# A change to a kernel

A Trainium2 kernel in raw Bass. Each change is traced through the code before it is run; then its result is given, and at the end why.

## The inputs

From the reference program:

~~~python
D_MODEL = 1024
BATCH = 1
SEQ = 512
DEPTH = 1
DEC_BATCH = 8
DEC_SEQ = 8
PAST_LEN = 4096
PAGE_SIZE = 128
D_CONV = D_MODEL // 2
CONV_W = 31
N_HEADS = 4
HEAD_DIM = D_MODEL // N_HEADS
D_MLSTM = N_HEADS * HEAD_DIM
D_FF = -(-8 * D_MODEL // (3 * 256)) * 256
CHUNK = 64
EPS = 1e-6
D_IN = 2 * D_CONV + 4 * D_MLSTM + 2 * N_HEADS + 2 * D_MODEL
kernel_name = "hybrid_conformer_mlstm_decode_step"
_drawn_inputs = setup_inputs
def setup_inputs(seed: int = 0) -> dict:
    key = jax.random.key(seed)
    ks = jax.random.split(key, 24)
    f32 = jnp.float32
    nrm = lambda k, shape, s: jax.random.normal(k, shape, f32) * s
    f_off = 2 * D_CONV + 4 * D_MLSTM + N_HEADS
    b_in = nrm(ks[5], (DEPTH, D_IN), 0.02)
    b_in = b_in.at[:, f_off:f_off + N_HEADS].add(3.0)
    return {
        "x_prompt": nrm(ks[0], (BATCH, SEQ, D_MODEL), 1.0),
        "x_sample": nrm(ks[1], (DEC_BATCH, DEC_SEQ, D_MODEL), 1.0),
        "cache_conv": nrm(ks[2], (DEPTH, DEC_BATCH, CONV_W - 1, D_CONV), 0.5),
        "state_mlstm_C": nrm(ks[3], (DEPTH, DEC_BATCH, N_HEADS, HEAD_DIM, HEAD_DIM), 0.05),
        "state_mlstm_n": nrm(ks[4], (DEPTH, DEC_BATCH, N_HEADS, HEAD_DIM), 0.1),
        "state_mlstm_m": nrm(ks[6], (DEPTH, DEC_BATCH, N_HEADS), 0.5),
        "g_mix_norm": 1.0 + nrm(ks[7], (DEPTH, D_MODEL), 0.02),
        "w_in": nrm(ks[8], (DEPTH, D_MODEL, D_IN), D_MODEL ** -0.5),
        "b_in": b_in,
        "w_dwconv": nrm(ks[9], (DEPTH, CONV_W, D_CONV), CONV_W ** -0.5),
        "b_dwconv": nrm(ks[10], (DEPTH, D_CONV), 0.02),
        "g_conv_norm": 1.0 + nrm(ks[11], (DEPTH, D_CONV), 0.02),
        "b_conv_norm": nrm(ks[12], (DEPTH, D_CONV), 0.02),
        "w_conv_out": nrm(ks[13], (DEPTH, D_CONV, D_MODEL), D_CONV ** -0.5),
        "g_mlstm_norm": 1.0 + nrm(ks[14], (DEPTH, D_MLSTM), 0.02),
        "w_out": nrm(ks[15], (DEPTH, D_MODEL, D_MODEL), D_MODEL ** -0.5),
        "g_ffn_norm": 1.0 + nrm(ks[16], (DEPTH, D_MODEL), 0.02),
        "w_ffn_in": nrm(ks[17], (DEPTH, D_MODEL, 2 * D_FF), D_MODEL ** -0.5),
        "w_ffn_out": nrm(ks[18], (DEPTH, D_FF, D_MODEL), D_FF ** -0.5),
        "g_final": 1.0 + nrm(ks[19], (D_MODEL,), 0.02),
    }
def setup_inputs(seed=0):
    import zlib
    import numpy as np
    out = dict(_drawn_inputs(seed))
    spreads = {}
    factors = {'b_dwconv': 4.055,
     'g_conv_norm': 6.853,
     'b_conv_norm': 8.0,
     'g_mlstm_norm': 8.0,
     'g_ffn_norm': 4.145,
     'g_final': 2.835}
    for name, (base, spread) in spreads.items():
        noise = np.random.default_rng([zlib.crc32(name.encode()), seed]).standard_normal(out[name].shape)
        drawn = base * np.exp(spread * noise) if base else spread * noise
        out[name] = __import__('jax').numpy.asarray(drawn.astype(out[name].dtype))
    for name, factor in factors.items():
        out[name] = (out[name] * factor).astype(out[name].dtype)
    return out
~~~

## The kernel

This version passes the check below. Parts that the changes do not touch are left out, as marked.

~~~python
from contextlib import ExitStack
import numpy as np
import concourse.bass as bass
from concourse import mybir
F32 = mybir.dt.float32
F32R = mybir.dt.float32r
ALU = mybir.AluOpType
ACT = mybir.ActivationFunctionType
P = 128
D = 1024
KT = D // P
TP, TS = 512, 64
T = TP + TS
HALF = T // 2
SB, SL = 8, 8
SG = SB // 2
GT = SG * SL
RING = 3
NH, HD = 4, 256
VE = HD + 1
NB = TP // P
DC = 512
CT = DC // P
CW = 31
PAST = CW - 1
FF = 2816
FT = FF // P
GROUPS = (8, 8, 6)
EPS = 1e-6
BIG = 1e30
U_A = 0
N_A = 2 * CT
U_B = U_A + N_A
PER_HEAD = 10
U_GA = U_B + NH * PER_HEAD
U_CO = U_GA + KT
N_CO = KT // 2
U_O = U_CO + N_CO
U_FF = U_O + KT
U_E, U_F, Q_E = [], [], []
# ... lines 41 to 47 left out
NU = _u
V_BIAS = 0
V_GMIX = U_CO
V_GFFN = V_GMIX + KT
V_GFIN = V_GFFN + KT
V_GMN = V_GFIN + KT
V_GCN = V_GMN + KT
V_BCN = V_GCN + CT
V_BDW = V_BCN + CT
V_WDW = V_BDW + CT
NV = V_WDW + CT * CW
I_G = 0
I_EM = 5
I_WS = 10
I_OFF = 15
I_WI = 21
NI = 22
OFF = {}
# ... lines 66 to 68 left out
S_USE, T_USE, I_USE, K_USE, PV_USE, CP_USE, CS_USE, N_USE, HT_USE = 0, 5, 10, 11, 13, 18, 20, 28, 29
USES = 32
READER = ["dve"] * 5 + ["act"] * 5 + ["act"] + ["act"] * 2 + ["act"] * 5 + ["act"] * 2 + ["dve"] * 8 + ["dve"] + ["dve"] * 3
ACT_USES, DVE_USES = READER.count("act"), READER.count("dve")
W_OFF = [0, 512, 896, 1152, 1280]
W_COLS = 1280 + TS
Y_POOL = 3
SQ1 = KT // 2 + 1
START = 1
C_B = START + N_A // 2
C_GA = C_B + NH * PER_HEAD // 2
C_CO = C_GA + KT // 2
C_O = C_CO + N_CO // 2
C2_HEADS, C3_HEADS = 4, 3
C2_CO, C3_CO = C2_HEADS + 1, C3_HEADS + 1
C2_NORM = C2_CO + N_CO // 2
C_E, C_F = [], []
_c, _c2, _c3 = C_O + 4, C2_NORM + 1, C3_CO + N_CO // 2
for _g in GROUPS:
    C_E.append((_c, _c, _c2, _c3))
    C_F.append(_c + _g // 2)
    _c, _c2, _c3 = _c + _g // 2 + 4, _c2 + _g // 2, _c3 + _g // 2
C2_END = _c2
POOL_SET = 17
DVE_HEAD_STEPS = 89
CONV_TAPS = (3, 4, 4, 4, 4, 4, 4, 4, 0, 0)
class Tally:
    def __init__(self, eng, sem):
        self.eng, self.sem, self.n, self.turn = eng, sem, 0, 0
    def on(self, ins):
        ins.then_inc(self.sem, 1)
        self.n += 1
    def settle(self, back=0):
        self.eng.wait_ge(self.sem, self.turn + (self.n - back))
    def loop(self, i, per):
        self.start, self.per, self.turn = self.n, per, i * per
    def end(self, iters):
        assert self.n - self.start == self.per, f"per iteration: {self.n - self.start}, not {self.per}"
        self.n, self.turn = self.start + iters * self.per, 0
def build(nc, xT, vecs, gate_w, gate_b, cache, w_cgcv, w_head, w_ga, w_co, w_o, w_fi, w_fo0, w_fo1, w_fo2,
          st_c, st_n, st_m, y, conv_p, conv_s, cn_p, m_p, c_s, n_s, m_s):
    with ExitStack() as ctx:
        place = [-(-nc.sbuf_base // 32) * 32]
        def sb(name, cols, dt=F32, parts=P):
            shape = [parts] + (list(cols) if isinstance(cols, (list, tuple)) else [cols])
            t = nc.alloc_sbuf_tensor_at(name, shape, dt, offset=place[0])
            place[0] += -(-4 * int(np.prod(shape[1:])) // 32) * 32
            return t
        def sem(name):
            return ctx.enter_context(nc.semaphore(name))
        x_base = place[0]
        x = sb("x", [KT, T])
        h_hi = sb("h_hi", [KT, T], F32R)
# ... lines 122 to 130 left out
        tmp = sb("tmp", [2, T])
        hf_base = place[0]
        hf = sb("hf", [2, T])
        acc = sb("acc", T)
        rs = sb("rs", T)
        merged_base = place[0]
        merged = sb("merged", [KT, T])
        conv = sb("conv", [CT, T])
        ident = sb("ident", P)
        xg_hi = nc.alloc_sbuf_tensor_at("xg_hi", [P, KT, T], F32R, offset=merged_base)
        pool_base = place[0]
        a_p = sb("a_p", [CT, PAST + TP])
        a_s = sb("a_s", [CT, SB, PAST + SL])
# ... lines 144 to 153 left out
        smask = sb("smask", TS)
        head_base = place[0]
        gw = sb("gw", [KT, 2 * NH])
        gstat = sb("gstat", [KT, P], F32R)
# ... lines 158 to 163 left out
        ft = sb("ft", T, parts=NH)
        seg = sb("seg", T, parts=NH)
        lfm = sb("lfm", T, parts=NH)
        lim = sb("lim", T, parts=NH)
        mrow = sb("mrow", T, parts=NH)
        nrow = sb("nrow", T, parts=NH)
        rows = sb("rows", NI * P, parts=NH)
        t8 = sb("t8", SB, parts=NH)
        mend = sb("mend", SB, parts=NH)
        drow = sb("drow", SB, parts=NH)
        sel = sb("sel", [NH, P], parts=NH)
        xg_lo = sb("xg_lo", [KT, T], F32R)
        assert place[0] <= nc.sbuf_usable_end
        place[0] = head_base
        qkv = sb("qkv", [3, 2, T])
        qk_flat = qkv[:, :, :, :].rearrange("p a b n -> p (a b n)")
        wvn = qk_flat[:, 0:NB * VE].rearrange("p (s v) -> p s v", s=NB)
        wvs = nc.alloc_sbuf_tensor_at("wvs", [P, SB, HD], F32R, offset=head_base + 4 * 2 * T)
        kvn = sb("kvn", [5, 2 * HD + 1])
        num = sb("num", [5, VE])
        wts = sb("wts", W_COLS)
        mdiag = sb("mdiag", [NB, P])
        msamp = sb("msamp", TS)
        cs = sb("cs", [SB, 2, HD])
        cp = sb("cp", [2, VE])
        cs_lo = sb("cs_lo", [RING, 2 * HD], F32R)
        stats = sb("stats", [5, 6])
        mv = sb("mv", [5, 2])
        small = sb("small", [4, 5])
        nq8 = sb("nq8", SB)
        nq1 = sb("nq1", 1)
        assert place[0] <= nc.sbuf_usable_end, place[0]
        place[0] = x_base
        qm = sb("qm", [2, SB * (2 * TS + SL)], F32R)
        cs_hi = sb("cs_hi", [RING, 2 * HD], F32R)
        inter = sb("inter", HD + SB)
        inter_lo = sb("inter_lo", HD)
        assert place[0] <= x_base + 4 * KT * T
        kv_hi = nc.alloc_sbuf_tensor_at("kv_hi", [P, 2 * HD], F32R, offset=hf_base)
        kv_lo = nc.alloc_sbuf_tensor_at("kv_lo", [P, 2 * HD], F32R, offset=hf_base + 4 * 2 * HD)
        stk = nc.alloc_sbuf_tensor_at("stk", [P, 2, 2 * HD], F32R, offset=hf_base + 4 * 2 * T)
        place[0] = pool_base
        ga = sb("ga", [KT, T])
        place[0] = head_base
        c_hi = sb("c_hi", [CT, T], F32R)
        c_lo = sb("c_lo", [CT, T], F32R)
        m_hi = sb("m_hi", [KT, T], F32R)
        m_lo = sb("m_lo", [KT, T], F32R)
        assert place[0] <= nc.sbuf_usable_end, place[0]
        place[0] = pool_base
        hid_hi = sb("hid_hi", [8, T], F32R)
        hid_lo = sb("hid_lo", [8, T], F32R)
        assert place[0] <= head_base + 2 * CT * T * 4
        ps = ctx.enter_context(nc.psum_tensor("ps", [P, 8, 512], F32))
        def slot(s):
            return ps[:, 2 * s:2 * s + 2, 0:HALF]
        def bank(k):
            return ps[:, 4 + k % 4, :]
        def halves(t, j):
            if isinstance(j, int):
                return t[:, j, :].rearrange("p (b n) -> p b n", b=2)
            return t[:, bass.ds(j, 1), :].rearrange("p o (b n) -> p (o b) n", b=2)
        def flat(t):
            return t[:, :].rearrange("p (b n) -> p b n", b=2)
        def row(t, j):
            if isinstance(j, int):
                return t[:, j, :]
            return t[:, bass.ds(j, 1), :].rearrange("p o n -> p (o n)")
        def vcol(c, parts=P):
            return vec[0:parts, c:c + 1] if isinstance(c, int) else vec[0:parts, bass.ds(c, 1)]
# ... lines 234 to 243 left out
        masks_ready = sem("masks_ready")
        head_bufs_set = sem("head_bufs_set")
        hi_ready = sem("hi_ready")
        lo_ready = sem("lo_ready")
# ... lines 248 to 265 left out
        fabs_ready = sem("fabs_ready")
        ln_ready = sem("ln_ready")
        mrow_ready = sem("mrow_ready")
        exps_in = sem("exp_rows_ready")
        exps_out = sem("exps_done")
        turned = sem("cols_turned")
        negm_spread = sem("negm_spread")
        mdiag_ready = sem("mdiag_ready")
        w_ready = sem("w_ready")
        qm_ready = sem("qm_ready")
        gb_used = sem("gb_used")
        attn_ready = sem("attn_ready")
        act_read = sem("bank_read_by_act")
        dve_read = sem("bank_read_by_dve")
        wv_ready = sem("wv_ready")
        place_ready = sem("placement_ready")
        kvsplit_ready = sem("samples_kv_split")
        wvs_ready = sem("wvs_ready")
        cshi_ready = sem("old_state_hi_ready")
        cslo_ready = sem("old_state_lo_ready")
        old_used = sem("old_state_used")
        x_reloaded = sem("x_reloaded")
        inter_ready = sem("inter_lo_ready")
        hm_ready = sem("hm_ready")
        rs_ready = sem("rs_ready")
        hvar_ready = sem("hvar_ready")
        hdev_ready = sem("hdev_ready")
        cp_stored = sem("cp_stored")
        cp_free = sem("cp_free")
        cs_stored = sem("cs_stored")
        out_stored = sem("out_stored")
        csum_ready = sem("csum_ready")
        cstat_done = sem("cstat_done")
        cdev_ready = sem("cdev_ready")
        csq_ready = sem("csq_ready")
        csq_added = sem("csq_added")
        cnorm_ready = sem("cnorm_ready")
# ... lines 303 to 323 left out
        def _(sp):
            for s in (slot_read[0], slot_read[1], act_read, dve_read, gb_used, hidlo_ready, cp_free):
                sp.sem_inc(s, START)
            sp.dma_start(vec[:, :], vecs).then_inc(vec_loaded, 16)
            sp.dma_start(gw[:, :, :], gate_w).then_inc(gw_loaded, 16)
# ... lines 329 to 337 left out
            def loads(base, w, count, cols=KT * P, first=0):
                with sp.Fori(first, count // 2) as i:
                    for s in range(2):
                        sp.wait_ge(lo_ready, i * 2 + (base + s - 1))
                        sp.dma_start(raw[:, s, 0:cols], w[bass.ds(i * 2 + s, 1)].rearrange("o p n -> (o p) n"))\
                          .then_inc(raw_loaded[s], 16)
# ... lines 344 to 364 left out
        def _(pool):
# ... lines 366 to 402 left out
                               base=0, pattern=[[-SL, SB], [0, SL]], channel_multiplier=1).then_inc(masks_ready, 1)
            pool.affine_select(out=onehot[:, :], in_=onehot[:, :], compare_op=ALU.is_ge, fill=0.0,
                               base=SL - 1, pattern=[[SL, SB]], channel_multiplier=-1).then_inc(masks_ready, 1)
            for k in range(KT):
                pool.wait_ge(hhi_ready, k + 1)
                pool.tensor_tensor(h_lo[:, k, :], hf[:, k % 2, :], h_hi[:, k, :].bitcast(F32), ALU.subtract)\
                    .then_inc(hlo_ready, 1)
            pool.wait_ge(mrow_ready, 1)
            pool.dma_start(m_p, mrow[:, TP - 1:TP]).then_inc(out_stored, 16)
            pool.wait_ge(exps_in, 1)
            pool.dma_start(m_s, mend[:, :]).then_inc(out_stored, 16)
            pool.wait_ge(out_stored, 32)
            pool.wait_ge(slot_read[2], C2_HEADS)
            pool.wait_ge(slot_read[3], C3_HEADS)
            pool.wait_ge(unit_done, N_A)
            pool.wait_ge(hf_ready, KT)
            pool.memset(qm[:, :, :].rearrange("p k n -> p (k n)").bitcast(F32), 0.0).then_inc(head_bufs_set, 1)
            pool.memset(num[:, 4, :], 0.0).then_inc(head_bufs_set, 1)
            pool.memset(kvn[:, :, 2 * HD:2 * HD + 1], 1.0).then_inc(head_bufs_set, 1)
            pool.dma_start(cs[:, :, :, :], st_c[0]).then_inc(cs_loaded, 16)
            pool.wait_ge(a_ready, 2 * CT)
            pool.dma_start(conv_p, a_p[:, :, TP:TP + PAST]).then_inc(out_stored, 16)
            pool.wait_ge(cache_loaded, 16)
            pool.dma_start(conv_s, a_s[:, :, :, SL:SL + PAST]).then_inc(out_stored, 16)
            def states(h, last=False):
                for b in range(SB):
                    pool.wait_ge(cshi_ready, h * SB + (b + 1))
                    pool.tensor_tensor(cs_lo[:, b % RING, :], cs[:, b, :, :].rearrange("p k v -> p (k v)"),
                                       cs_hi[:, b % RING, :].bitcast(F32), ALU.subtract).then_inc(cslo_ready, 1)
                for g in range(2):
                    pool.wait_ge(act_read, h * ACT_USES + (START + READER[:K_USE + g].count("act") + 1))
                    pool.tensor_tensor(wvs[0:3 * GT, g * SG:g * SG + SG, :],
                                       stk[0:3 * GT, g, HD:2 * HD].bitcast(F32).unsqueeze(1)
                                       .broadcast_to([3 * GT, SG, HD]),
                                       oh96[0:3 * GT, :].unsqueeze(2).broadcast_to([3 * GT, SG, HD]), ALU.mult)\
                        .then_inc(wvs_ready, 1)
                pool.wait_ge(act_read, h * ACT_USES + (START + ACT_USES))
                pool.dma_start(cn_p[bass.ds(h, 1)].rearrange("o p k v -> (o p) k v"), cp[:, :, :])\
                    .then_inc(cp_stored, 16)
                pool.wait_ge(dve_read, h * DVE_USES + (START + 13))
                pool.dma_start(c_s[bass.ds(h, 1)].rearrange("o p b k v -> (o p) b k v"), cs[:, :, :, :])\
                    .then_inc(cs_stored, 16)
# ... lines 445 to 452 left out
            states(NH - 1, last=True)
            pool.wait_ge(dve_read, START + NH * DVE_USES)
            pool.dma_start(n_s, nnew[:, :, :, :]).then_inc(out_stored, 16)
            for j in range(CT):
                pool.wait_ge(chi_ready, j + 1)
                pool.tensor_tensor(c_lo[:, j, :], conv[:, j, :], c_hi[:, j, :].bitcast(F32), ALU.subtract)\
                    .then_inc(clo_ready, 1)
            pool.wait_ge(cp_stored, 16 * NH)
            pool.wait_ge(out_stored, 16 * 5)
            with pool.Fori(0, KT) as j:
                pool.wait_ge(mhi_ready, j + 1)
                pool.tensor_tensor(row(m_lo, j), row(merged, j), row(m_hi, j).bitcast(F32), ALU.subtract)\
                    .then_inc(mlo_ready, 1)
            pool.wait_ge(rs_ready, 3)
            for g, n in enumerate(GROUPS):
                with pool.Fori(0, n // 2) as i:
                    for s in range(2):
# ... lines 470 to 472 left out
                        pool.tensor_tensor(row(hid_lo, i * 2 + s), hf[:, s, :], row(hid_hi, i * 2 + s).bitcast(F32),
                                           ALU.subtract).then_inc(hidlo_ready, 1)
            pool.wait_ge(xfin_ready, KT)
            for b in range(2):
# ... lines 477 to 485 left out
        def _(act):
            steps = Tally(act, act_step)
            def split_hi(pair, s, first=False):
                act.wait_ge(raw_loaded[s], pair * 16 + 16)
                if not first:
                    act.wait_ge(unit_done, pair * 2 + (s - 1))
                act.activation(w_hi[:, s, :], raw[:, s, :], ACT.Copy).then_inc(hi_ready, 1)
            act.wait_ge(consts_ready, 3)
            steps.on(act.activation(warm[:, :], eps[:, :], ACT.Copy))
            act.wait_ge(vec_loaded, 16)
            for k in range(KT):
                act.wait_ge(x_loaded[k], 16)
                act.activation(xg_hi[:, k, :], x[:, k, :], ACT.Copy, scale=vcol(V_GMIX + k)).then_inc(xghi_ready, 1)
                if k >= 2:
                    act.wait_ge(sq_added_odd if k % 2 else sq_added, k // 2)
# ... lines 501 to 510 left out
            def deviation(s, done_sem, n):
                act.wait_ge(done_sem, n)
                act.activation(flat(rs), slot(s), ACT.Sqrt, bias=eps[:, :]).then_inc(slot_read[s], 1)
            def norm_hi(k):
                act.wait_ge(hf_ready, k + 1)
                act.activation(h_hi[:, k, :], hf[:, k % 2, :], ACT.Copy).then_inc(hhi_ready, 1)
            def conv_gate(pair):
                act.wait_ge(slot_read[0], pair + START + 1)
                act.activation(tmp[:, pair % 2, :], tmp[:, pair % 2, :], ACT.Sigmoid, bias=vcol(2 * pair))\
                    .then_inc(sig_ready, 1)
# ... lines 521 to 523 left out
            for g in range(2):
                act.activation(gt[:, g, :].rearrange("p (b n) -> p b n", b=2),
                               ps[64 * g + 32:64 * g + 32 + NH, 4:6, 0:HALF], ACT.Copy).then_inc(gt_ready, 1)
            split_hi(1, 0)
            conv_gate(0)
# ... lines 529 to 553 left out
            def keep_negm(h):
                act.wait_ge(negm_spread, h + 1)
                act.activation(halves(negm, h), slot(3 - h % 2), ACT.Copy).then_inc(slot_read[3 - h % 2], 1)
            keep_negm(0)
            split_hi(4, 1)
            for h in range(1, NH):
                keep_negm(h)
            def evac_bias(h, j, dst):
                act.wait_ge(unit_done, h * PER_HEAD + (U_B + j + 1))
                act.activation(dst, slot(j % 2), ACT.Identity, bias=vcol(h * PER_HEAD + (U_B + j)))\
                    .then_inc(slot_read[j % 2], 1)
            act.wait_ge(head_bufs_set, 3)
            act.wait_ge(slot_read[2], C2_HEADS)
            act.wait_ge(slot_read[1], C_B)
            with act.Fori(0, NH) as h:
                def hi_of(j):
                    split_hi(h * (PER_HEAD // 2) + (U_B + j + 2) // 2, j % 2)
                def use(k):
                    act.wait_ge(attn_ready, h * USES + (k + 1))
# ... lines 573 to 577 left out
                def gcol(item, parts=P):
                    return cols[0:parts, item, bass.ds(h, 1)]
                for s in range(NB):
                    act.activation(wts[:, W_OFF[s]:W_OFF[s] + P], mdiag[:, s, :], ACT.Exp, bias=gcol(I_G + s))\
                        .then_inc(w_ready, 1)
                    for t in range(s + 1, NB):
                        o = W_OFF[s] + (t - s) * P
                        act.activation(wts[:, o:o + P], negm[:, bass.ds(h, 1), t * P:t * P + P]
                                       .rearrange("p o n -> p (o n)"), ACT.Exp,
                                       bias=gcol(OFF[s, t])).then_inc(w_ready, 1)
                act.activation(wts[0:TS, W_OFF[NB]:W_COLS], msamp[0:TS, :], ACT.Exp, bias=gcol(I_G + NB, TS))\
                    .then_inc(w_ready, 1)
                hi_of(3)
# ... lines 591 to 593 left out
                def old_hi(b):
                    if b >= RING:
                        act.wait_ge(old_used, h * SB + (b - RING + 1))
                    act.activation(cs_hi[:, b % RING, :], cs[:, b, :, :].rearrange("p k v -> p (k v)"), ACT.Copy)\
                        .then_inc(cshi_ready, 1)
                act.wait_ge(cs_loaded, h * 16 + 16)
                for b in range(RING):
                    old_hi(b)
                for i in range(5):
                    use(T_USE + i)
                    n = P if i < NB else TS
                    act.activation(kvn[0:n, i, 0:2 * HD], bank(T_USE + i)[0:n, :], ACT.Copy).then_inc(act_read, 1)
                for b in range(RING, SB):
                    old_hi(b)
                use(I_USE)
                act.activation(inter_lo[0:TS, :], bank(I_USE)[TS:P, 0:HD], ACT.Copy).then_inc(inter_ready, 1)
                act.activation(inter[0:TS, :], bank(I_USE)[0:TS, 0:HD + SB], ACT.Copy).then_inc(act_read, 1)
                for g in range(2):
                    use(K_USE + g)
                    act.activation(stk[0:3 * GT, g, :], bank(K_USE + g)[0:3 * GT, :], ACT.Copy).then_inc(act_read, 1)
                for j in range(6, 8):
                    hi_of(j)
                    act.wait_ge(unit_done, h * PER_HEAD + (U_B + j + 1))
                    act.activation(halves(merged, h * 2 + (j - 6)), slot(j % 2), ACT.Sigmoid,
                                   bias=vcol(h * PER_HEAD + (U_B + j))).then_inc(slot_read[j % 2], 1)
                for i in range(5):
                    use(PV_USE + i)
                    n = P if i < NB else TS
                    act.activation(num[0:n, i, :], bank(PV_USE + i)[0:n, 0:VE], ACT.Copy).then_inc(act_read, 1)
                act.wait_ge(cp_free, h + START)
                for k in range(2):
                    use(CP_USE + k)
                    act.activation(cp[:, k, :], bank(CP_USE + k)[:, 0:VE], ACT.Copy).then_inc(act_read, 1)
                act.wait_ge(hvar_ready, h + 1)
                act.activation(small[:, 2, :], small[:, 1, :], ACT.Sqrt, bias=eps[:, :]).then_inc(hdev_ready, 1)
                for j in range(8, 10):
                    hi_of(j)
                    act.wait_ge(unit_done, h * PER_HEAD + (U_B + j + 1))
                    act.wait_ge(gb_used, h * 2 + START)
                    act.activation(halves(tmp, j % 2), slot(j % 2), ACT.Sigmoid,
                                   bias=vcol(h * PER_HEAD + (U_B + j))).then_inc(slot_read[j % 2], 1)
            def ga_unit(i, s):
                split_hi(i + (U_GA + 2) // 2, s)
                act.wait_ge(unit_done, i * 2 + (U_GA + s + 1))
                act.activation(halves(ga, i * 2 + s), slot(s), ACT.Sigmoid, bias=vcol(i * 2 + (U_GA + s)))\
                    .then_inc(slot_read[s], 1)
            act.wait_ge(dve_read, START + NH * DVE_USES)
            act.wait_ge(out_stored, 16 * 4)
            ga_unit(0, 0)
# ... lines 643 to 651 left out
            for j in range(CT):
# ... lines 653 to 657 left out
                act.wait_ge(csilu_ready, j + 1)
                act.activation(c_hi[:, j, :], conv[:, j, :], ACT.Copy).then_inc(chi_ready, 1)
            for i, s in ((2, 1), (3, 0), (3, 1)):
                ga_unit(i, s)
# ... lines 662 to 664 left out
            with act.Fori(0, N_CO // 2) as i:
                for p in range(2):
                    for o in range(2):
                        j = i * 4 + (2 * p + o)
                        act.wait_ge(m_ready, j + 1)
                        act.activation(row(m_hi, j), row(merged, j), ACT.Copy).then_inc(mhi_ready, 1)
                        if o == 0:
                            split_hi(i + (U_CO + 2) // 2, p)
            def squares(i, base, contents, sq_base, last=False):
                for s in range(2):
                    act.wait_ge(slot_read[s], i + (contents + 1))
# ... lines 676 to 688 left out
            for g, n in enumerate(GROUPS):
                with act.Fori(0, n // 2) as i:
                    for p in range(2):
# ... lines 692 to 695 left out
                        act.wait_ge(hid_ready, i * 2 + (Q_E[g] + p + 1))
                        act.activation(row(hid_hi, i * 2 + p), hf[:, p, :], ACT.Copy).then_inc(hidhi_ready, 1)
                if g < len(GROUPS) - 1:
                    with act.Fori(0, KT // 2) as i:
# ... lines 700 to 706 left out
        def _(pe):
# ... lines 708 to 721 left out
            def mean(s, weights, src, done):
                for b in range(2):
                    last = pe.matmul(ps[:, 2 * s + b, 0:HALF], weights[:, :], src[:, b * HALF:b * HALF + HALF],
                                     start=True, stop=True)
                last.then_inc(done, 1)
            pe.wait_ge(gstat_hi, 2)
            pe.wait_ge(gstat_lo, 2)
            def gate_tile(k):
                pe.wait_ge(xglo_ready, k + 1)
                for src in (xg_hi, xg_lo):
                    for b in range(2):
                        last = pe.matmul(ps[:, 4 + b, 0:HALF], gstat[:, k, :], src[:, k, b * HALF:b * HALF + HALF],
                                         start=(k == 0 and src is xg_hi), stop=(k == KT - 1 and src is xg_lo))
                if k == KT - 1:
                    last.then_inc(gates_done, 1)
            gate_tile(0)
            gate_tile(1)
            def beside_first_unit(k):
                if k + 2 < KT:
                    gate_tile(k + 2)
                elif k == KT - 1:
                    pe.wait_ge(consts_ready, 2)
                    pe.wait_ge(sq_added, SQ1)
                    mean(3, mean_d, acc, sum_done)
# ... lines 746 to 769 left out
            with pe.Fori(0, NH) as h:
                def head_unit(j, beside=None):
                    unit(h * PER_HEAD + (U_B + j), j % 2, j % 2, h * (PER_HEAD // 2) + (C_B + j // 2), h_hi, h_lo, KT,
                         ready=beside)
                def use(k):
                    samples = (S_USE + 4, T_USE + 4, PV_USE + 4, HT_USE + 2)
                    if k + 1 in samples and k >= 3:
                        read(k - 3)
                    if k in samples:
                        return
                    if k == 0:
                        pe.wait_ge(act_read, h * ACT_USES + START)
                        pe.wait_ge(dve_read, h * DVE_USES + START)
                    elif k >= 4:
                        read(k - 4)
                def read(k):
                    if READER[k] == "act":
                        pe.wait_ge(act_read, h * ACT_USES + (READER[:k].count("act") + START + 1))
                    else:
                        pe.wait_ge(dve_read, h * DVE_USES + (READER[:k].count("dve") + START + 1))
                for j in range(6):
                    head_unit(j)
                for s in range(2):
                    pe.wait_ge(slot_read[s], h * (PER_HEAD // 2) + (C_B + 2))
                for s in range(5):
                    use(S_USE + s)
                    t0, n, rows_ = (s * P, TP - s * P, P) if s < NB else (TP, TS, TS)
                    for k in range(2):
                        last = pe.matmul(bank(S_USE + s)[0:rows_, 0:n], qkv[:, 1, k, t0:t0 + rows_],
                                         qkv[:, 0, k, t0:t0 + n], start=(k == 0), stop=(k == 1))
                    last.then_inc(attn_ready, 1)
                for s in range(2):
                    pe.wait_ge(slot_read[s], h * (PER_HEAD // 2) + (C_B + 3))
                for s in range(5):
                    use(T_USE + s)
                    n = P if s < NB else TS
                    for c in range(4):
                        last = pe.transpose(bank(T_USE + s)[0:n, c * P:c * P + P],
                                            qkv[:, 1 + c // 2, c % 2, s * P:s * P + n], ident[:, :])
                    last.then_inc(attn_ready, 1)
                use(I_USE)
                pe.wait_ge(qm_ready, h * 2 + 2)
                def old_state(b):
                    pe.wait_ge(cslo_ready, h * SB + (b + 1))
                    for src in ((cs_hi, cs_lo) if b == 0 else (cs_lo, cs_hi)):
                        n = 2 * TS if src is cs_hi else TS
                        for k in range(2):
                            last = pe.matmul(bank(I_USE)[0:n, 0:HD], qm[:, k, b * 2 * TS:b * 2 * TS + n],
                                             src[:, b % RING, k * HD:k * HD + HD], start=(b == 0 and k == 0 and n > TS),
                                             stop=(b == SB - 1 and k == 1 and n > TS))
                    last.then_inc(old_used, 1)
                head_unit(6, beside=old_state)
                pe.wait_ge(n_loaded, 16)
                for k in range(2):
                    last = pe.matmul(bank(I_USE)[0:TS, HD:HD + SB], qkv[:, 0, k, TP:T],
                                     nst[:, bass.ds(h, 1), k, :].rearrange("p o b -> p (o b)"),
                                     start=(k == 0), stop=(k == 1))
                last.then_inc(attn_ready, 1)
                pe.wait_ge(place_ready, 4)
                pe.wait_ge(kvsplit_ready, h * 2 + 2)
                for g in range(2):
                    use(K_USE + g)
                    for c, (of_hi, of_lo) in enumerate(((2, 0), (1, 3))):
                        for first, src in ((of_hi, kv_hi), (of_lo, kv_lo)):
                            last = pe.matmul(bank(K_USE + g)[0:3 * GT, c * HD:c * HD + HD],
                                             place3[0:TS, g, first:first + 3, :].rearrange("p r t -> p (r t)"),
                                             src[0:TS, c * HD:c * HD + HD], start=(src is kv_hi), stop=(src is kv_lo))
                    last.then_inc(attn_ready, 1)
                head_unit(7)
                for t in range(5):
                    use(PV_USE + t)
                    if t == 0:
                        read(T_USE + 4)
                    if t < NB:
                        for s in range(t + 1):
                            o = W_OFF[s] + (t - s) * P
                            last = pe.matmul(bank(PV_USE + t)[:, 0:VE], wts[:, o:o + P], kvn[:, s, HD:2 * HD + 1],
                                             start=(s == 0), stop=(s == t))
                    else:
                        last = pe.matmul(bank(PV_USE + t)[0:TS, 0:VE], wts[0:TS, W_OFF[NB]:W_COLS],
                                         kvn[0:TS, NB, HD:2 * HD + 1], start=True, stop=True)
                    last.then_inc(attn_ready, 1)
                pe.wait_ge(wv_ready, h * NB + NB)
                for k in range(2):
                    use(CP_USE + k)
                    for s in range(NB):
                        last = pe.matmul(bank(CP_USE + k)[:, 0:VE], kvn[:, s, k * P:k * P + P], wvn[:, s, :],
                                         start=(s == 0), stop=(s == NB - 1))
                    last.then_inc(attn_ready, 1)
                pe.wait_ge(wvs_ready, h * 2 + 2)
                def state_update(b):
                    use(CS_USE + b)
                    for k in range(2):
                        last = pe.matmul(bank(CS_USE + b)[:, k * HD:k * HD + HD],
                                         stk[0:3 * GT, b // SG, k * P:k * P + P],
                                         wvs[0:3 * GT, b, :], start=True, stop=True)
                    last.then_inc(attn_ready, 1)
                head_unit(8, beside=state_update)
                use(N_USE)
                for k in range(2):
                    last = pe.matmul(bank(N_USE)[:, k * SB:k * SB + SB], kvn[0:TS, NB, k * P:k * P + P],
                                     wb[0:TS, bass.ds(h, 1), :].rearrange("p o b -> p (o b)"), start=True, stop=True)
                last.then_inc(attn_ready, 1)
                head_unit(9)
                pe.wait_ge(hm_ready, h * 5 + 5)
                for v in range(2):
                    use(HT_USE + v)
                    for s in range(NB):
                        last = pe.transpose(bank(HT_USE + v)[:, s * P:s * P + P], num[:, s, v * P:v * P + P],
                                            ident[:, :])
                    last.then_inc(attn_ready, 1)
                use(HT_USE + 2)
                for v in range(2):
                    last = pe.transpose(bank(HT_USE + 2)[:, v * TS:v * TS + TS], num[0:TS, NB, v * P:v * P + P],
                                        ident[0:TS, 0:TS])
                last.then_inc(attn_ready, 1)
            def ga_unit(i, s):
                unit(i * 2 + (U_GA + s), s, s, i + C_GA, h_hi, h_lo, KT)
            ga_unit(0, 0)
            pe.wait_ge(act_read, START + NH * ACT_USES)
            pe.wait_ge(dve_read, START + NH * DVE_USES)
            pe.wait_ge(csum_ready, 1)
            mean(2, mean_c, acc, cstat_done)
# ... lines 893 to 900 left out
            def two_units(base, count_before, hi, lo, nkt, ready_sem, ready_base):
                with pe.Fori(0, KT // 2) as i:
                    for s in range(2):
                        unit(i * 2 + (base + s), s, s, i + count_before, hi, lo, nkt,
                             ready=(lambda k: pe.wait_ge(ready_sem, ready_base + k + 1)) if s == 0 else None)
# ... lines 906 to 923 left out
            def ffn_input(k):
                if k == KT - 1:
                    pe.wait_ge(sq_added, SQ1 + KT)
                    pe.wait_ge(slot_read[2], C2_NORM)
                    mean(2, mean_d, acc, sum_done)
                pe.wait_ge(h2lo_ready, k + 1)
# ... lines 930 to 941 left out
        def _(dve):
            steps = Tally(dve, dve_step)
            def split_lo(u, s):
                dve.wait_ge(hi_ready, u + 1)
                dve.tensor_tensor(w_lo[:, s, :], raw[:, s, :], w_hi[:, s, :].bitcast(F32), ALU.subtract)\
                    .then_inc(lo_ready, 1)
            def add_square(k):
                dve.wait_ge(sq_ready, k + 1)
                if k == 0:
                    dve.tensor_copy(acc[:, :], tmp[:, 0, :]).then_inc(sq_added, 1)
                else:
                    dve.wait_ge(sq_added, k // 2)
                    dve.tensor_tensor(acc[:, :], acc[:, :], tmp[:, 0, :], ALU.add).then_inc(sq_added, 1)
            def rstd(s, contents, n):
                dve.wait_ge(slot_read[s], contents)
                dve.reciprocal(rs[:, :], rs[:, :]).then_inc(rs_ready, 1)
            dve.wait_ge(vec_loaded, 16)
            for k in range(KT):
                dve.wait_ge(x_loaded[k], 16)
                dve.wait_ge(xghi_ready, k + 1)
                dve.scalar_tensor_tensor(xg_lo[:, k, :], x[:, k, :], vcol(V_GMIX + k), xg_hi[:, k, :].bitcast(F32),
                                         ALU.mult, ALU.subtract).then_inc(xglo_ready, 1)
                if k == 1:
                    split_lo(0, 0)
# ... lines 966 to 978 left out
            def scaled(u):
                dve.wait_ge(unit_done, u + 1)
                dve.tensor_tensor(halves(cvt if u % 2 else tmp, u // 2 % 2), slot(u % 2), flat(rs), ALU.mult)\
                    .then_inc(slot_read[u % 2], 1)
            def conv_input(pair):
                dve.wait_ge(slot_read[1], pair + START + 1)
                dve.wait_ge(sig_ready, pair + 1)
                v, sg, bias = cvt[:, pair % 2, :], tmp[:, pair % 2, :], vcol(2 * pair + 1)
                dve.scalar_tensor_tensor(a_p[:, pair, PAST:PAST + TP], v[:, 0:TP], bias, sg[:, 0:TP],
                                         ALU.add, ALU.mult).then_inc(a_ready, 1)
                dve.scalar_tensor_tensor(a_s[:, pair, :, PAST:PAST + SL], v[:, TP:T].rearrange("p (b n) -> p b n", b=SB),
                                         bias, sg[:, TP:T].rearrange("p (b n) -> p b n", b=SB),
                                         ALU.add, ALU.mult).then_inc(a_ready, 1)
            def normalised(k):
                if k >= 2:
                    dve.wait_ge(hlo_ready, k - 1)
                dve.scalar_tensor_tensor(hf[:, k % 2, :], x[:, k, :], vcol(V_GMIX + k), rs[:, :], ALU.mult, ALU.mult)\
                    .then_inc(hf_ready, 1)
# ... lines 997 to 1048 left out
            def total(t):
                return ft[:, t * P + P - 1:t * P + P]
            def item(n):
                return rows[:, n * P:n * P + P]
# ... lines 1053 to 1064 left out
            def per_sample(t):
                return t.rearrange("p (b j) -> p b j", b=SB)
            def spread(t):
                return t.unsqueeze(2).broadcast_to([NH, SB, SL])
# ... lines 1069 to 1106 left out
            dve.wait_ge(slot_read[3], C3_HEADS)
            dve.wait_ge(head_bufs_set, 3)
            dve.wait_ge(a_ready, 2 * CT)
            with dve.Fori(0, NH) as h:
                steps.loop(h, DVE_HEAD_STEPS)
                tap = [0]
                def lo_of(j):
                    split_lo(h * PER_HEAD + (U_B + j + 2), j % 2)
                    taps(j)
                def taps(j):
                    for _ in range(CONV_TAPS[j]):
                        conv_tap(tap[0])
                        tap[0] += 1
                def conv_tap(w):
                    out = row(conv, h)
                    wcol = vcol(h * CW + (V_WDW + w))
                    outs = (out[:, 0:TP], out[:, TP:T].rearrange("p (b j) -> p b j", b=SB))
                    ins = (row(a_p, h)[:, w:w + TP],
                           a_s[:, bass.ds(h, 1), :, w:w + SL].rearrange("p o b n -> p (o b) n"))
                    for o, a in zip(outs, ins):
                        if w == 0:
                            steps.on(dve.tensor_scalar(o, a, wcol, vcol(h + V_BDW), ALU.mult, ALU.add))
                        else:
                            steps.settle(back=1)
                            steps.on(dve.scalar_tensor_tensor(o, a, wcol, o, ALU.mult, ALU.add))
                def use(k):
                    dve.wait_ge(attn_ready, h * USES + (k + 1))
                def evacuated(s, n):
                    dve.wait_ge(slot_read[s], h * (PER_HEAD // 2) + (C_B + n))
                def hcol(item, parts=P):
                    return cols[0:parts, item, bass.ds(h, 1)]
# ... lines 1138 to 1148 left out
                def alone(part, k):
                    return qm[:, k, :].rearrange("p (b t) -> p b t", b=SB)[:, :, part * TS:part * TS + SL]
# ... lines 1151 to 1154 left out
                for k in range(2):
                    dve.tensor_tensor(alone(1, k), qkv[:, 0, k, TP:T].rearrange("p (b j) -> p b j", b=SB),
                                      alone(0, k).bitcast(F32), ALU.subtract).then_inc(qm_ready, 1)
                lo_of(4)
                split_lo(h * PER_HEAD + (U_B + 7), 1)
                for s in range(5):
                    use(S_USE + s)
                    dve.wait_ge(w_ready, h * 11 + (4, 7, 9, 10, 11)[s])
                    parts, o, n = (P, W_OFF[s], TP - s * P) if s < NB else (TS, W_OFF[s], TS)
                    dve.tensor_tensor(wts[0:parts, o:o + n], bank(S_USE + s)[0:parts, 0:n], wts[0:parts, o:o + n],
                                      ALU.mult).then_inc(dve_read, 1)
                taps(5)
                dve.wait_ge(act_read, h * ACT_USES + (START + 5))
                w5 = hcol(I_WS + NB, TS)
                k5, v5 = kvn[0:TS, NB, 0:HD], kvn[0:TS, NB, HD:2 * HD]
                steps.on(dve.tensor_copy(kv_hi[0:TS, 0:HD], k5))
                steps.on(dve.tensor_scalar(kv_hi[0:TS, HD:2 * HD], v5, w5, None, ALU.mult))
                steps.settle()
                dve.tensor_tensor(kv_lo[0:TS, 0:HD], k5, kv_hi[0:TS, 0:HD].bitcast(F32), ALU.subtract)\
                    .then_inc(kvsplit_ready, 1)
                dve.scalar_tensor_tensor(kv_lo[0:TS, HD:2 * HD], v5, w5, kv_hi[0:TS, HD:2 * HD].bitcast(F32),
                                         ALU.mult, ALU.subtract).then_inc(kvsplit_ready, 1)
                use(I_USE)
                for s in range(NB):
                    dve.wait_ge(act_read, h * ACT_USES + (START + s + 1))
                    dve.tensor_scalar(wvn[:, s, :], kvn[:, s, HD:2 * HD + 1], hcol(I_WS + s), None, ALU.mult)\
                        .then_inc(wv_ready, 1)
                lo_of(6)
                lo_of(7)
                dve.wait_ge(act_read, h * ACT_USES + (START + 13))
                wi = hcol(I_WI, TS)
                steps.on(dve.tensor_tensor(nq8[0:TS, :], inter[0:TS, HD:HD + SB], onehot[0:TS, :], ALU.mult))
                steps.on(dve.scalar_tensor_tensor(num[0:TS, NB, 0:HD], inter[0:TS, 0:HD], wi, num[0:TS, NB, 0:HD],
                                                  ALU.mult, ALU.add))
                steps.settle()
                steps.on(dve.scalar_tensor_tensor(num[0:TS, NB, 0:HD], inter_lo[0:TS, :], wi, num[0:TS, NB, 0:HD],
                                                  ALU.mult, ALU.add))
                steps.on(dve.reduce_sum(nq1[0:TS, :], nq8[0:TS, :], axis=mybir.AxisListType.X))
                steps.settle()
                steps.on(dve.scalar_tensor_tensor(num[0:TS, NB, HD:VE], nq1[0:TS, :], wi, num[0:TS, NB, HD:VE],
                                                  ALU.mult, ALU.add))
                for i in range(5):
                    steps.on(dve.bn_stats(stats[:, i, :], num[:, i, 0:HD]))
                em = cols[:, I_EM:I_EM + 5, bass.ds(h, 1)].rearrange("p i o -> p (i o)")
                steps.settle()
                steps.on(dve.scalar_tensor_tensor(small[:, 0, :], num[:, :, HD], -1.0, num[:, :, HD],
# ... lines 1201 to 1211 left out
                for b in range(SB):
                    use(CS_USE + b)
                    c = cs[:, b, :, :].rearrange("p k v -> p (k v)")
                    dve.scalar_tensor_tensor(c, c, dec[:, bass.ds(h, 1), b:b + 1].rearrange("p o b -> p (o b)"),
                                             bank(CS_USE + b), ALU.mult, ALU.add).then_inc(dve_read, 1)
                use(N_USE)
                nn = nnew[:, bass.ds(h, 1), :, :].rearrange("p o k b -> p (o k b)")
                dve.tensor_tensor(nn, nn, bank(N_USE)[:, 0:2 * SB], ALU.add).then_inc(dve_read, 1)
                dve.wait_ge(hdev_ready, h + 1)
                steps.on(dve.reciprocal(small[:, 2, :], small[:, 2, :]))
# ... lines 1222 to 1224 left out
                for i in range(5):
                    dve.tensor_scalar(num[:, i, 0:HD], num[:, i, 0:HD], mv[:, i, 0:1], small[:, 3, i:i + 1],
                                      ALU.subtract, ALU.mult).then_inc(hm_ready, 1)
                for j in (8, 9):
                    lo_of(j)
# ... lines 1230 to 1232 left out
                assert tap[0] == CW
                dve.wait_ge(gb_used, h * 2 + (START + 2))
                for v in range(2):
                    use(HT_USE + v)
                    m = row(merged, h * 2 + v)[:, 0:TP]
                    dve.scalar_tensor_tensor(m, bank(HT_USE + v), vcol(h * 2 + (V_GMN + v)), m, ALU.mult, ALU.mult)\
                        .then_inc(dve_read, 1)
                use(HT_USE + 2)
                for v in range(2):
# ... lines 1242 to 1244 left out
                    if v:
                        ins.then_inc(dve_read, 1)
                    else:
                        steps.on(ins)
# ... lines 1249 to 1273 left out
            with dve.Fori(2, KT // 2) as i:
                for s in range(2):
                    split_lo(i * 2 + (U_GA + s + 2), s)
            dve.wait_ge(dve_read, START + NH * DVE_USES)
            dve.wait_ge(slot_read[0], C_CO)
            dve.wait_ge(slot_read[1], C_CO)
            with dve.Fori(0, N_CO // 2) as i:
                for p in range(2):
# ... lines 1282 to 1289 left out
                    split_lo(i * 2 + (U_CO + p + 2), p)
            def add_units(i, base, contents, sq_base=None, last=False):
                for s in range(2):
                    dve.wait_ge(unit_done, i * 2 + (base + s + 1))
# ... lines 1294 to 1312 left out
            def hidden(g, i, p):
# ... lines 1314 to 1319 left out
                dve.wait_ge(silu_ready, i * 2 + (Q_E[g] + p + 1))
                dve.wait_ge(hidlo_ready, i * 2 + (START + Q_E[g]))
                dve.wait_ge(unit_done, i * 4 + (U_E[g] + 2 * p + 2))
                dve.tensor_tensor(halves(hf, p), slot(2 * p + 1), halves(tmp, p), ALU.mult)\
# ... lines 1324 to 1348 left out
def kernel(**inputs):
# ... lines 1350 to 1352 left out
    def blocks(w):
        k, n = w.shape[0] // P, w.shape[1] // P
        return w.reshape(k, P, n, P).transpose(2, 1, 0, 3).reshape(n, P, k * P)
    def per_tile(v):
        return v.reshape(-1, P).T
# ... lines 1358 to 1363 left out
    def heads(d):
        return np.concatenate([d[n][2 * h:2 * h + 2] for h in range(NH) for n in ("q", "k", "v", "og", "gb")])
    def pairs(p, q):
        return np.stack([p, q], 1).reshape((-1,) + p.shape[1:])
# ... lines 1368 to 1401 left out
    args = [nc.dram_tensor(k, v.shape, F32, kind="ExternalInput").ap() for k, v in ins.items()]
    args += [nc.dram_tensor(f"{k}_out", v, F32, kind="ExternalOutput").ap() for k, v in outs.items()]
# ... lines 1404 to 1418 left out
~~~

## The check

Each version is built for the chip and then run in the instruction-level simulator with its race detector on. The run must end, and the outputs must be finite and agree with the reference within bounds. A version can fail by a data race, a semaphore race, a deadlock, NaN or inf, wrong values, a read of memory that it has not written, or a refusal by the build. The simulator fills memory that was never written with NaN and refuses most reads of bytes that still belong to an earlier tile.

## Change 1, to the kernel above

~~~diff
--- before.py
+++ after.py
@@ -91,7 +91,7 @@
 C2_END = _c2
 POOL_SET = 17
 DVE_HEAD_STEPS = 89
-CONV_TAPS = (3, 4, 4, 4, 4, 4, 4, 4, 0, 0)
+CONV_TAPS = (4, 5, 5, 5, 4, 4, 2, 2, 0, 0)
 class Tally:
     def __init__(self, eng, sem):
         self.eng, self.sem, self.n, self.turn = eng, sem, 0, 0
@@ -179,13 +179,16 @@
         qk_flat = qkv[:, :, :, :].rearrange("p a b n -> p (a b n)")
         wvn = qk_flat[:, 0:NB * VE].rearrange("p (s v) -> p s v", s=NB)
         wvs = nc.alloc_sbuf_tensor_at("wvs", [P, SB, HD], F32R, offset=head_base + 4 * 2 * T)
-        kvn = sb("kvn", [5, 2 * HD + 1])
+        kvn_base = place[0]
+        kvn = sb("kvn", [5, 2 * HD + 2])
         num = sb("num", [5, VE])
+        wts_base = place[0]
         wts = sb("wts", W_COLS)
         mdiag = sb("mdiag", [NB, P])
         msamp = sb("msamp", TS)
         cs = sb("cs", [SB, 2, HD])
         cp = sb("cp", [2, VE])
+        cs_lo_base = place[0]
         cs_lo = sb("cs_lo", [RING, 2 * HD], F32R)
         stats = sb("stats", [5, 6])
         mv = sb("mv", [5, 2])
@@ -195,10 +198,16 @@
         assert place[0] <= nc.sbuf_usable_end, place[0]
         place[0] = x_base
         qm = sb("qm", [2, SB * (2 * TS + SL)], F32R)
+        cs_hi_base = place[0]
         cs_hi = sb("cs_hi", [RING, 2 * HD], F32R)
         inter = sb("inter", HD + SB)
         inter_lo = sb("inter_lo", HD)
         assert place[0] <= x_base + 4 * KT * T
+        w2_hi = nc.alloc_sbuf_tensor_at("wts_hi", [P, W_OFF[NB]], F32R, offset=cs_hi_base)
+        w2_lo = nc.alloc_sbuf_tensor_at("wts_lo", [P, W_OFF[NB]], F32R, offset=wts_base)
+        v_hi = nc.alloc_sbuf_tensor_at("v_hi", [P, NB, VE + 1], F32R, offset=cs_lo_base)
+        kvn_lo = nc.alloc_sbuf_tensor_at("kvn_lo", [P, 5, 2 * HD + 2], F32R, offset=kvn_base)
+        assert W_OFF[NB] <= RING * 2 * HD and NB * (VE + 1) <= RING * 2 * HD
         kv_hi = nc.alloc_sbuf_tensor_at("kv_hi", [P, 2 * HD], F32R, offset=hf_base)
         kv_lo = nc.alloc_sbuf_tensor_at("kv_lo", [P, 2 * HD], F32R, offset=hf_base + 4 * 2 * HD)
         stk = nc.alloc_sbuf_tensor_at("stk", [P, 2, 2 * HD], F32R, offset=hf_base + 4 * 2 * T)
@@ -281,6 +290,8 @@
         place_ready = sem("placement_ready")
         kvsplit_ready = sem("samples_kv_split")
         wvs_ready = sem("wvs_ready")
+        pvhi_ready = sem("weights_and_v_hi_ready")
+        pvlo_ready = sem("weights_and_v_lo_ready")
         cshi_ready = sem("old_state_hi_ready")
         cslo_ready = sem("old_state_lo_ready")
         old_used = sem("old_state_used")
@@ -418,7 +429,7 @@
             pool.wait_ge(hf_ready, KT)
             pool.memset(qm[:, :, :].rearrange("p k n -> p (k n)").bitcast(F32), 0.0).then_inc(head_bufs_set, 1)
             pool.memset(num[:, 4, :], 0.0).then_inc(head_bufs_set, 1)
-            pool.memset(kvn[:, :, 2 * HD:2 * HD + 1], 1.0).then_inc(head_bufs_set, 1)
+            pool.memset(kvn[:, :, 2 * HD:2 * HD + 2], 1.0).then_inc(head_bufs_set, 1)
             pool.dma_start(cs[:, :, :, :], st_c[0]).then_inc(cs_loaded, 16)
             pool.wait_ge(a_ready, 2 * CT)
             pool.dma_start(conv_p, a_p[:, :, TP:TP + PAST]).then_inc(out_stored, 16)
@@ -611,6 +622,10 @@
                 for g in range(2):
                     use(K_USE + g)
                     act.activation(stk[0:3 * GT, g, :], bank(K_USE + g)[0:3 * GT, :], ACT.Copy).then_inc(act_read, 1)
+                act.wait_ge(dve_read, h * DVE_USES + (START + 5))
+                act.activation(w2_hi[:, :], wts[:, 0:W_OFF[NB]], ACT.Copy).then_inc(pvhi_ready, 1)
+                act.wait_ge(act_read, h * ACT_USES + (START + 5))
+                act.activation(v_hi[:, :, :], kvn[:, 0:NB, HD:2 * HD + 2], ACT.Copy).then_inc(pvhi_ready, 1)
                 for j in range(6, 8):
                     hi_of(j)
                     act.wait_ge(unit_done, h * PER_HEAD + (U_B + j + 1))
@@ -840,11 +855,16 @@
                     use(PV_USE + t)
                     if t == 0:
                         read(T_USE + 4)
+                        pe.wait_ge(pvlo_ready, h * 2 + 2)
                     if t < NB:
                         for s in range(t + 1):
                             o = W_OFF[s] + (t - s) * P
-                            last = pe.matmul(bank(PV_USE + t)[:, 0:VE], wts[:, o:o + P], kvn[:, s, HD:2 * HD + 1],
-                                             start=(s == 0), stop=(s == t))
+                            pe.matmul(bank(PV_USE + t)[:, 0:VE + 1], w2_hi[:, o:o + P], v_hi[:, s, :],
+                                      start=(s == 0), stop=False)
+                            pe.matmul(bank(PV_USE + t)[:, 0:HD], w2_hi[:, o:o + P], kvn_lo[:, s, HD:2 * HD],
+                                      start=False, stop=False)
+                            last = pe.matmul(bank(PV_USE + t)[:, 0:VE + 1], w2_lo[:, o:o + P], v_hi[:, s, :],
+                                             start=False, stop=(s == t))
                     else:
                         last = pe.matmul(bank(PV_USE + t)[0:TS, 0:VE], wts[0:TS, W_OFF[NB]:W_COLS],
                                          kvn[0:TS, NB, HD:2 * HD + 1], start=True, stop=True)
@@ -1179,6 +1199,13 @@
                     dve.wait_ge(act_read, h * ACT_USES + (START + s + 1))
                     dve.tensor_scalar(wvn[:, s, :], kvn[:, s, HD:2 * HD + 1], hcol(I_WS + s), None, ALU.mult)\
                         .then_inc(wv_ready, 1)
+                dve.wait_ge(pvhi_ready, h * 2 + 1)
+                dve.tensor_tensor(w2_lo[:, :], wts[:, 0:W_OFF[NB]], w2_hi[:, :].bitcast(F32), ALU.subtract)\
+                    .then_inc(pvlo_ready, 1)
+                dve.wait_ge(wv_ready, h * NB + NB)
+                dve.wait_ge(pvhi_ready, h * 2 + 2)
+                dve.tensor_tensor(kvn_lo[:, 0:NB, HD:2 * HD], kvn[:, 0:NB, HD:2 * HD], v_hi[:, :, 0:HD].bitcast(F32),
+                                  ALU.subtract).then_inc(pvlo_ready, 1)
                 lo_of(6)
                 lo_of(7)
                 dve.wait_ge(act_read, h * ACT_USES + (START + 13))
~~~

### Trace

1. The hunks, in order.
- `CONV_TAPS` becomes (4,5,5,5,4,4,2,2,0,0): placement of the conv taps on VectorE.
- `kvn` widens to [5, 514]; `kvn_base`, `wts_base`, `cs_lo_base`, `cs_hi_base` are recorded.
- Four F32R aliases: `w2_hi` [128,1280] on `cs_hi`, `w2_lo` [128,1280] on `wts`, `v_hi` [128,4,258] on `cs_lo`, `kvn_lo` [128,5,514] on `kvn`.
- Semaphores `pvhi_ready`, `pvlo_ready`.
- GpSimd memset covers `kvn` columns 512:514.
- ScalarE: copies `wts` to `w2_hi` and `kvn[:,0:4,256:514]` to `v_hi`.
- TensorE: waits on `pvlo_ready`; three matmuls per (t, s) into `bank(PV_USE + t)`, 258, 256 and 258 columns.
- VectorE: two in-place subtractions, into `w2_lo` and `kvn_lo`.

2. Taps. 4+5+5+5+4+4+2+2 = 31 = CW, so `assert tap[0] == CW` holds; each tap is two steps, 62 as before, so `DVE_HEAD_STEPS = 89` is unchanged. `steps.settle(back=1)` still waits for the instruction two back, the previous write of the same half.

3. Space. A `kvn` row grows from 513 to 514 words: 10260 bytes padded to 10272, now 10280 padded to 10304, 32 bytes more. The total cannot be formed, as allocations are left out. The aliases fit: 1280 ≤ 1536 and 1032 ≤ 1536. `c_hi`, `c_lo`, `m_hi` and `m_lo` restart at `head_base` and do not move.

4. Are `cs_hi` and `cs_lo` dead when ScalarE overwrites them? Their reader is `old_state(b)` on TensorE. ScalarE has passed `use(K_USE + 1)`, `attn_ready` ≥ 32h+13, raised by a matmul issued after `old_state(7)`. The Trainium skill, page "PSUM — Partial Sum Buffer", states that matmuls start and complete in program order. GpSimd's last subtraction, which reads `cs_hi` and writes `cs_lo`, precedes `old_state(7)` through `pe.wait_ge(cslo_ready, h*8+8)`. ScalarE's own `old_hi(7)` precedes that through `cshi_ready`. All old users are finished.

5. Are the sources ready? `dve_read` ≥ h·DVE_USES+1+5, with DVE_USES = 5+8+1+3 = 17: values 6, 23, 57 for h = 0, 1, 3, the fifth `wts` multiply of that head. `act_read` ≥ h·15+6 (ACT_USES = 5+1+2+5+2): 6, 21, 51, the fifth `kvn` copy. Columns 512:514 come from the memset, behind `act.wait_ge(head_bufs_set, 3)`. No unwritten byte is read.

6. Next head's writes over the aliases. `old_hi(0)` of head h+1 follows ScalarE's `use(PV_USE + 4)` of head h, so the PV matmuls that read `w2_hi` are complete. GpSimd writes `cs_lo` after `cshi_ready` of head h+1, later still, and VectorE's reads of `w2_hi` and `v_hi` precede PV through `pvlo_ready`. The `Exp` writes to `wts` and the copies to `kvn` of head h+1 follow the same `use`; the CP matmuls that read `kvn` are covered by `use(CP_USE + k)`.

7. `w2_lo` in place. `dve.wait_ge(pvhi_ready, h*2+1)` (1, 3, 7) orders it after the ScalarE read of `wts` and, through step 5, after VectorE's own multiplies. Output and first input are the same bytes, element for element. Columns 1280:1344, used by the fp32 matmul at t = 4, are untouched.

8. `kvn_lo` in place destroys v in blocks 0..3. Who else reads those bytes? The `wvn` multiplies: `dve.wait_ge(wv_ready, h*NB+NB)` waits for all four (4, 8, 16). The `v_hi` copy: `pvhi_ready` ≥ 2h+2. The CP matmuls read `kvn[:, s, k*P:k*P+P]`, columns 0:256, the k part. `k5`, `v5`, PV at t = 4 and N_USE read block 4. The `kvn_lo` shape equals the new `kvn` shape, so rows coincide. No reader of full v is left behind the overwrite in the printed lines.

9. Names. `w2_lo` and `kvn_lo[:,0:4,256:512]` are written by VectorE under those names before TensorE reads them; `w2_hi` and `v_hi` by ScalarE. After the aliases, `cs_hi`, `cs_lo`, `wts` and `kvn` columns 0:512 are rewritten under their own names in head h+1 before being read. The ones columns of `kvn` lie outside the `kvn_lo` slice written. The CP read of `kvn` columns 0:256 touches bytes never written as `kvn_lo`.

10. Deadlock? VectorE now blocks on `pvhi_ready` before `lo_of(6)`. ScalarE reaches its increments after `use(K_USE + 1)`. TensorE's K matmuls need `head_unit(6)`, `kvsplit_ready` ≥ 2h+2 and `read(7)`, `read(8)`. The low weights of unit 6 come from `lo_of(4)`, those of unit 7 from `split_lo(... U_B + 7, 1)`; both, the `kvsplit_ready` increments and the five `dve_read` increments stand before the new wait. `read(7)`, `read(8)` are ScalarE T copies, earlier in its stream. TensorE then runs `head_unit(7)`, which needs slot 1 freed from unit 5 only, and waits on `pvlo_ready` ≥ 2h+2, raised before `lo_of(6)`. `lo_of(6)` needs `hi_of(6)`, which needs `unit_done` of unit 6 and a load gated by `lo_ready` of unit 6. No cycle. The body of `unit` is left out.

11. Semaphore counts. `pvhi_ready` has two increments a head, both from ScalarE, whose queue the same skill page calls strict FIFO; the wait at 2h+1 means the `w2_hi` copy. `pvlo_ready` is waited only at 2h+2: 2, 4, 8. Increments of head h+1 come after ScalarE's and VectorE's later work of head h, which depends on PV and so on those waits having passed.

12. Accumulation. t = 0: bank(13) = PSUM bank 5; t = 3: bank(16) = bank 4. The first matmul has `start=True`, clears the bits of the bank, and writes 258 columns on 128 partitions, the widest of the group. The 256-column matmul and all later ones add where bits are set. One `start` per bank, `stop` on the last. 258 ≤ 512. For t = 3 the offsets are 384, 768, 1024, 1152, ending at 1280. Column 256 collects hi·1 + lo·1, the denominator; column 257 duplicates it and ScalarE reads only `0:VE`.

13. Legality and values. Both operands of each new matmul are F32R, 128 rows, even widths 258 and 256. Row starts: `v_hi` steps 1032 bytes; `kvn_lo` starts at 2056s+1024 bytes, all multiples of 8. The Trainium skill does not say more on float32r widths. VectorE inputs both start at partition 0 in SBUF; shapes [128,4,256] match. The sum is hi·hi + hi·lo + lo·hi; only the second-order lo·lo term is dropped, and 1.0 has no low part.

14. Weighing. No certain fault appears. The riskiest new access is the in-place write of `kvn_lo` over v, closed by `dve.wait_ge(wv_ready, h * NB + NB)` and `dve.wait_ge(pvhi_ready, h * 2 + 2)`; next is `w2_hi` over `cs_hi`, closed by `use(K_USE + g)`. What remains possible is, first, a build refusal from the 32 added bytes or two added semaphores, then a complaint about aliased names. The version is expected to pass.

Verdict before the run: it passes the check (chance of passing: 77 in 100).

### Result

The version passed the check.

## Why change 1 passed

A near version failed with a data race:

~~~text
RaceCondition: Single-core race (core 0)
WRITE(kvn_lo_123) without proper synchronization with prior op READ(kvn_103) which is DVE instruction #164, but this WRITE is only synchronized with DVE instructions through #163.
Prior Instruction I-5844 : DVE TensorScalarPtr out=[dt.float32@qkv_101_set:[[3456, 128], [1, 257]]] in=[dt.float32@kvn_103_set+256:[[2570, 128], [1, 257]], dt.float32@cols_72_set:R[DVE_tmp_5849][[88, 128], [1, 1]]] op0=AluOpType.mult reverse0=False op1=AluOpType.bypass reverse1=False apply_transpose=False is_tensor_scalar_addr=False is_scalar_tensor_tensor=False is_tensor_tensor_scan=False negate_second_output=False  update:S[wv_ready]++1
[cut]
~~~

From that version to this one:

~~~diff
--- before.py
+++ after.py
@@ -92,5 +92,5 @@
 POOL_SET = 17
 DVE_HEAD_STEPS = 89
-CONV_TAPS = (3, 4, 4, 4, 4, 4, 4, 4, 0, 0)
+CONV_TAPS = (4, 5, 5, 5, 4, 4, 2, 2, 0, 0)
 class Tally:
     def __init__(self, eng, sem):
@@ -1203,4 +1203,5 @@
                 dve.tensor_tensor(w2_lo[:, :], wts[:, 0:W_OFF[NB]], w2_hi[:, :].bitcast(F32), ALU.subtract)\
                     .then_inc(pvlo_ready, 1)
+                dve.wait_ge(wv_ready, h * NB + NB)
                 dve.wait_ge(pvhi_ready, h * 2 + 2)
                 dve.tensor_tensor(kvn_lo[:, 0:NB, HD:2 * HD], kvn[:, 0:NB, HD:2 * HD], v_hi[:, :, 0:HD].bitcast(F32),
~~~

The weakest place is the in-place write of `kvn_lo[:, 0:NB, HD:2 * HD]`, which lies on the same bytes as v in `kvn`. Two groups read that v first: the four `wvn` multiplies on VectorE and the `v_hi` copy on ScalarE. `dve.wait_ge(wv_ready, h * NB + NB)` (4, 8, 12, 16) waits for all four multiplies, and `dve.wait_ge(pvhi_ready, h * 2 + 2)` waits for the copy.

The near version lacked the first wait. Its message names the pair: `WRITE(kvn_lo_123)` against `READ(kvn_103)` by I-5844, whose input starts at `+256`, spans 257 elements, has row step 2570 = 5 × 514 and updates `S[wv_ready]++1`. That is `dve.tensor_scalar(wvn[:, s, :], kvn[:, s, HD:2 * HD + 1], ...)`. The write was synchronised through #163 and the read was #164; the input offset `+256` = 0 × 514 + 256 and the output without an offset make it the multiply for `s` = 0.

The rule comes from the message: program order on VectorE does not count as synchronisation between a read and a later write of the same bytes; a wait or an explicit drain is required. In the earlier passing kernel these multiplies needed no such wait, because no printed VectorE line wrote `kvn` and TensorE waited on `wv_ready` before the CP matmuls.

The Trainium skill, page "VectorE: DVE Perf Modes", measures stale data for a read after a write only; this write-after-read case on a chip is not run.

The trace in hindsight. Step 8 decided it: it listed the readers of v and named the `wv_ready` wait whose absence makes the near version race. Step 14 ranked that write first.

Steps 3, 10 and 13 rested on unseen matter: the SBUF total, the left-out body of `unit`, and float32r widths of 258 columns. Step 6 relied on ScalarE's left-out lines not writing the aliases early.

The result settles, for the build and the simulator, the 32 added bytes, the two added semaphores, the float32r widths, the aliased names and the accuracy without the lo·lo product. Behaviour on a chip is not run.

To carry over. When a change overwrites a buffer in place under an aliased name, list every earlier reader of those bytes, including readers on the same engine, and check that a wait (or, for a reader on the same engine, an explicit drain) covers the last read of each before the write.
